# A change to a kernel

A Trainium2 kernel in Tile. Each change is traced through the code before it is run; then its result is given, and at the end why.

## The inputs

From the reference program:

~~~python
D_MODEL = 1024
BATCH = 1
SEQ = 512
DEPTH = 2
N_MIXERS = 2
N_LAYERS_A = (DEPTH + 1) // 2
N_LAYERS_B = DEPTH // 2
A_HEADS = 4
A_QK_DIM = D_MODEL // (2 * A_HEADS)
A_V_DIM = D_MODEL // A_HEADS
A_CHUNK = 128
A_HQ = A_HEADS * A_QK_DIM
A_HV = A_HEADS * A_V_DIM
A_IN_COLS = 2 * A_HQ + 2 * A_HV + 2 * A_HEADS
B_HEADS = 8
B_HEAD_DIM = D_MODEL // (2 * B_HEADS)
B_V_DIM = 2 * B_HEAD_DIM
B_ROT_DIM = B_HEAD_DIM // 4
ROPE_THETA = 500000.0
Q_BLOCK = 128
B_IN_COLS = 3 * D_MODEL
N_EXPERTS = 16
N_GROUPS = 4
EXPERTS_PER_GROUP = N_EXPERTS // N_GROUPS
TOP_K = 2
D_EXPERT = 512
MOE_BLOCK = 128
EPS = 1e-6
kernel_name = "hybrid_mlstm_diffattn_grouped_moe"
_drawn_inputs = setup_inputs
def setup_inputs(seed: int = 0) -> dict:
    key = jax.random.key(seed)
    ks = jax.random.split(key, 24)
    f32 = jnp.float32
    nrm = lambda k, shape, s: jax.random.normal(k, shape, f32) * s
    offs = jax.random.randint(ks[2], (BATCH, 1), 0, 4096, dtype=jnp.int32)
    positions = offs + jnp.arange(SEQ, dtype=jnp.int32)[None, :]
    f_bias = jnp.linspace(3.0, 6.0, A_HEADS, dtype=f32)[None, :] + nrm(ks[8], (N_LAYERS_A, A_HEADS), 0.1)
    i_bias = nrm(ks[9], (N_LAYERS_A, A_HEADS), 0.1)
    return {
        "x": nrm(ks[0], (BATCH, SEQ, D_MODEL), 1.0),
        "c": nrm(ks[1], (BATCH, D_MODEL), 1.0),
        "positions": positions,
        "norm1": 1.0 + nrm(ks[3], (DEPTH, D_MODEL), 0.02),
        "norm2": 1.0 + nrm(ks[4], (DEPTH, D_MODEL), 0.02),
        "w_ada": nrm(ks[5], (DEPTH, D_MODEL, 6 * D_MODEL), 0.5 * D_MODEL ** -0.5),
        "b_ada": nrm(ks[6], (DEPTH, 6 * D_MODEL), 0.02),
        "a_w_in": nrm(ks[7], (N_LAYERS_A, D_MODEL, A_IN_COLS), D_MODEL ** -0.5),
        "a_b_if": jnp.concatenate([i_bias, f_bias], axis=-1),
        "a_h_norm": 1.0 + nrm(ks[10], (N_LAYERS_A, A_HV), 0.02),
        "a_w_out": nrm(ks[11], (N_LAYERS_A, A_HV, D_MODEL), A_HV ** -0.5),
        "b_w_in": nrm(ks[12], (N_LAYERS_B, D_MODEL, B_IN_COLS), D_MODEL ** -0.5),
        "b_q_norm": 1.0 + nrm(ks[13], (N_LAYERS_B, B_HEAD_DIM), 0.02),
        "b_k_norm": 1.0 + nrm(ks[14], (N_LAYERS_B, B_HEAD_DIM), 0.02),
        "b_lam_q1": nrm(ks[15], (N_LAYERS_B, B_HEAD_DIM), 0.1),
        "b_lam_k1": nrm(ks[16], (N_LAYERS_B, B_HEAD_DIM), 0.1),
        "b_lam_q2": nrm(ks[17], (N_LAYERS_B, B_HEAD_DIM), 0.1),
        "b_lam_k2": nrm(ks[18], (N_LAYERS_B, B_HEAD_DIM), 0.1),
        "b_o_norm": 1.0 + nrm(ks[19], (N_LAYERS_B, B_V_DIM), 0.02),
        "b_w_out": nrm(ks[20], (N_LAYERS_B, D_MODEL, D_MODEL), D_MODEL ** -0.5),
        "w_router": nrm(ks[21], (D_MODEL, N_EXPERTS), D_MODEL ** -0.5),
        "router_bias": nrm(ks[22], (N_EXPERTS,), 0.01),
        "moe_w_gu": nrm(ks[23], (DEPTH, N_EXPERTS, D_MODEL, 2 * D_EXPERT), D_MODEL ** -0.5),
        "moe_w_down": nrm(jax.random.fold_in(key, 99), (DEPTH, N_EXPERTS, D_EXPERT, D_MODEL), D_EXPERT ** -0.5),
    }
def setup_inputs(seed=0):
    import zlib
    import numpy as np
    out = dict(_drawn_inputs(seed))
    spreads = {}
    factors = {'norm1': 2.78,
     'a_h_norm': 3.254,
     'b_q_norm': 8.0,
     'b_k_norm': 8.0,
     'b_lam_q1': 2.977,
     'b_lam_k1': 3.399,
     'b_lam_q2': 3.238,
     'b_lam_k2': 4.015,
     'b_o_norm': 5.079}
    for name, (base, spread) in spreads.items():
        noise = np.random.default_rng([zlib.crc32(name.encode()), seed]).standard_normal(out[name].shape)
        drawn = base * np.exp(spread * noise) if base else spread * noise
        out[name] = __import__('jax').numpy.asarray(drawn.astype(out[name].dtype))
    for name, factor in factors.items():
        out[name] = (out[name] * factor).astype(out[name].dtype)
    return out
~~~

## The kernel

This version passes the check below. Parts that the changes do not touch are left out, as marked.

~~~python
import math
from contextlib import ExitStack, nullcontext
from itertools import chain, islice
import numpy as np
import concourse.bass as bass
import concourse.tile as tile
from concourse import mybir
from concourse.bass import ds
from concourse._compat import with_exitstack
F32 = mybir.dt.float32
F32R = mybir.dt.float32r
BF16 = mybir.dt.bfloat16
# ... lines 13 to 15 left out
AX = mybir.AxisListType
PSUM = bass.MemoryType.PSUM
DRAM = bass.MemoryType.DRAM
P = 128
S = 512
D = 1024
NT = S // P
NK = D // P
# ... lines 24 to 41 left out
CS = 64
N_RAW = 4
# ... lines 44 to 52 left out
def trunk(ctx, tc, x, c, positions, norm1, norm2, w_ada, b_ada, a_w_in, a_b_if, a_h_norm, a_w_out,
# ... lines 54 to 56 left out
    V, A, T, G, SP = nc.vector, nc.scalar, nc.tensor, nc.gpsimd, nc.sync
    const = ctx.enter_context(tc.tile_pool(name="const", bufs=1))
    raws = ctx.enter_context(tc.tile_pool(name="raws", bufs=N_RAW))
    wsp = ctx.enter_context(tc.tile_pool(name="wsp", bufs=3))
    small = ctx.enter_context(tc.tile_pool(name="small", bufs=2))
    dram = ctx.enter_context(tc.tile_pool(name="dram", bufs=1, space=DRAM))
# ... lines 63 to 69 left out
    def t_tile(name):
        return ps_t.tile([P, 512], F32, tag="t", name=name)
    queue = []
    clock = [0, 0]
    def later(delay, fn):
        clock[1] += 1
        queue.append((clock[0] + delay * 1.5, clock[1], fn))
    def run_first():
        first = min(queue, key=lambda q: q[:2])
        queue.remove(first)
        first[2]()
    def step(most=2):
        clock[0] += 1
        for _ in range(most):
            if queue and min(q[0] for q in queue) <= clock[0]:
                run_first()
    def drain():
        while queue:
            clock[0] = max(clock[0], min(q[0] for q in queue))
            run_first()
    ordered = tc.keep_in_program_order
    live = {}
    def take(what, most):
        while live.get(what, 0) >= most:
            run_first()
        live[what] = live.get(what, 0) + 1
    def give(what):
        live[what] -= 1
    start = wsp.tile([P, 4, P], F32, tag="whi", name="start")
    crow, vrow, vrow2, jp = start[0:NK, 0], start[:, 1], start[0:16, 2], start[:, 3]
    SP.dma_start(crow, c.rearrange("o (r p) -> (o r) p", p=P))
    xt = []
    for t in range(NT):
        x_t = const.tile([P, D], F32, name=f"x{t}")
        SP.dma_start(x_t, x[0, t * P:(t + 1) * P, :])
        xt.append(x_t)
        if t < 3:
            SP.dma_start((vrow[0:96], vrow[96:112], vrow2)[t],
                         (b_ada, norm1, norm2)[t].rearrange("l (r p) -> (l r) p", p=P))
    def past(dst):
        G.iota(dst, pattern=[[1, P]], base=0, channel_multiplier=-1, allow_small_or_imprecise_dtypes=True)
    ident = const.tile([P, P], F32, name="ident")
    before = const.tile([P, P], BF16, name="before")
    ones_b = const.tile([P, P], BF16, name="ones_b")
    V.memset(ones_b, 1.0)
    ones_f = const.tile([P, P], F32, name="ones_f")
    V.memset(ones_f, 1.0)
    nhalf = const.tile([P, 16], F32, name="nhalf")
    V.memset(nhalf, -0.5)
    past(jp)
    V.tensor_scalar(ident, jp, 0.0, None, op0=ALU.is_equal)
    V.tensor_scalar(before, jp, 0.0, None, op0=ALU.is_gt)
    pc = t_tile("pc")
    T.transpose(pc[:, 0:NK], crow, ident[0:NK, 0:NK])
# ... lines 124 to 129 stand in the diff
    T.transpose(pv[:, 0:112], vrow[0:112, :], ident[0:112, 0:112])
    T.transpose(pv[:, 112:128], vrow2, ident[0:16, 0:16])
    vcol = const.tile([P, P], F32, name="vcol")
    V.tensor_copy(vcol, pv[:, 0:P])
    badc = vcol[:, 0:96].rearrange("p (l j k) -> p l j k", l=2, j=6)
    n1c = vcol[:, 96:112].rearrange("p (l k) -> p l k", l=2)
    n2c = vcol[:, 112:128].rearrange("p (l k) -> p l k", l=2)
    wrt = const.tile([P, NK, NE], F32, name="wrt")
    rbias = const.tile([P, NE], F32, name="rbias")
    eidx = const.tile([P, NE], F32, name="eidx")
    left = const.tile([P, EPG, EPG], F32, name="left")
    jidx = const.tile([P, 16, NE], F32, name="jidx")
    full = const.tile([1, NT, NE], F32, name="full")
    twin = const.tile([CS, P], F32, name="twin")
    hoff = const.tile([P, 1], F32, name="hoff")
    marks = const.tile([P, 2, NT, 2], F32, name="marks")
    gw = const.tile([P, 2, NT], F32, name="gw")
    awr = const.tile([P, NK, NE], F32, name="awr")
    swr = const.tile([P, NE], F32, name="swr")
    slot = const.tile([P, P], F32, name="slot")
    h2ds, yds = [], []
    for l in range(2):
        h2ds.append(dram.tile([S, D], F32, name=f"h2d{l}"))
        yds.append(dram.tile([2 * S, D], F32, name=f"yd{l}"))
    def hold(dst, kt=NK - 1):
        G.tensor_copy(dst, mod[0:dst.shape[0], 0, 0, kt:kt + 1])
    def moe_constants():
        ints = dict(allow_small_or_imprecise_dtypes=True)
        hold(wrt[:, 0, 0:1])
        hold(rbias[:, 0:1])
        SP.dma_start(wrt, w_router.rearrange("(k p) e -> p k e", p=P))
        SP.dma_start(rbias, router_bias.rearrange("(o e) -> o e", o=1).to_broadcast([P, NE]))
        G.iota(eidx, pattern=[[1, NE]], base=0, channel_multiplier=0, **ints)
        G.iota(left, pattern=[[1, EPG], [-1, EPG]], base=0, channel_multiplier=0, **ints)
        V.tensor_scalar(left, left, 0.0, None, op0=ALU.is_gt)
        G.iota(jidx, pattern=[[1, 16], [0, NE]], base=0, channel_multiplier=0, **ints)
        G.iota(full, pattern=[[P, NT], [0, NE]], base=0, channel_multiplier=0, **ints)
        V.tensor_copy(twin[:, 0:CS], ident[0:CS, 0:CS])
        V.tensor_copy(twin[:, CS:], ident[0:CS, 0:CS])
        V.memset(hoff[0:CS], 2.0 * OOB)
        V.memset(hoff[CS:], 2.0 * OOB + 1.0)
        for q in range(2):
            mq = marks[:, q].rearrange("p (k t) c -> p k t c", k=2)
            G.iota(mq[:, :, :, 0], pattern=[[1, 2], [2 * P, 2]], base=4 * P * q - OOB, channel_multiplier=2, **ints)
            G.iota(mq[:, :, :, 1], pattern=[[0, 2], [P, 2]], base=2 * P * q - OOB, channel_multiplier=1, **ints)
        G.iota(slot, pattern=[[1, P]], base=0, channel_multiplier=0, **ints)
    loads, last, act_last = [], [], []
    def load(src, a, n, name, where=None, after=None):
        pool, tag, bufs = where or (raws, "raw", N_RAW)
        raw = pool.tile([P, a, n], F32, tag=tag, name=name, bufs=bufs)
        if after is not None:
            G.tensor_copy(raw[:, 0, 0:1], after)
        with tc.issue_after(last[0].ins) if last else nullcontext():
            loads.append(SP.dma_start(raw, src))
        return raw
    def split(raw, a, n, name, on=V):
        hi = wsp.tile([P, a, n], F32R, tag="whi", name=name + "h")
        lo = wsp.tile([P, a, n], F32R, tag="wlo", name=name + "l", bufs=N_LO)
        A.activation(hi, raw, AF.Copy)
        on.tensor_tensor(lo, raw, hi.bitcast(F32), op=ALU.subtract)
        return hi, lo
    def triple(p0, p1, xh, xl, hi, lo, first, last):
        hi, lo = hi.rearrange("p o n -> p (o n)"), lo.rearrange("p o n -> p (o n)")
        order = [(ps, n, i) for i in range(3) for n, ps in enumerate((p0, p1))]
        for ps, n, i in sorted(order, key=lambda o: o[1]) if last else order:
# ... lines 195 to 231 stand in the diff
            ps = (y_tile, t_tile)[hf](f"rowada{j}{hf}")
            for ch in range(2):
                raw = load(wk(w_ada[0, ch * 512:(ch + 1) * 512, j * D + hf * 512:j * D + (hf + 1) * 512]), 4, 512,
                           f"ada0{j}{hf}{ch}", where[2 * i + ch])
                for k in range(4):
                    T.matmul(ps[k * 32:(k + 1) * 32], cpad[:, ch * 4 + k], raw[:, k], start=ch == 0, stop=ch == 1)
            row = room[0].tile([P, 512], F32, tag="acc", name=f"row0{j}{hf}", bufs=2)
            if i:
                A.activation(row, ps, AF.Copy)
            else:
                V.tensor_copy(row, ps)
            rows.append(row)
        def sums():
            ps = t_tile(f"psada0{hf}")
            for i, row in enumerate(rows[::-1]):
                for k in range(4):
                    T.matmul(ps[:, i * 4 + k:i * 4 + k + 1], row[:, k * P:(k + 1) * P], ones_f[:, 0:1], start=True,
                             stop=True)
            c4 = slice(hf * 4, hf * 4 + 4)
            V.tensor_tensor(mod[:, 0, 0:2, c4], ps[:, 0:8].rearrange("p (a k) -> p a k", a=2), badc[:, 0, 0:2, c4],
                            op=ALU.add)
        return sums
    def modulation_parts(l):
        for i, j in (((0, 2), (0, 3), (0, 4), (0, 5), (1, 0), (1, 1)), ((1, 2), (1, 3), (1, 4), (1, 5)))[l]:
            yield from ada(i, j)
    def modscale(l, j, nrm, name):
        a = small.tile([P, NK], F32, tag="modscale", name=name, bufs=4)
        V.tensor_scalar(a, mod[:, l, j], 1.0, None, op0=ALU.add)
        V.tensor_tensor(a, a, nrm, op=ALU.mult)
        return a
    def rowbcast(dst, col):
        for hf in range(2):
            ps = y_tile("psrow")
            for k in range(4):
                T.transpose(ps[:, k * P:(k + 1) * P], col[:, hf * 4 + k:hf * 4 + k + 1].to_broadcast([P, P]), ident)
            A.activation(dst[:, hf * 512:(hf + 1) * 512], ps, AF.Copy)
    def rstd_of(src, ncol, count, name, pows=[]):
        r = small.tile([P, ncol], F32, tag=f"rstd{ncol}", name=name, bufs=4)
        V.tensor_scalar(r, src, 1.0 / count, EPS, op0=ALU.mult, op1=ALU.add)
        pows.append(G.tensor_tensor(r, r, nhalf[:, 0:ncol], op=ALU.pow))
        return r
    def normed_T(l, t, pool, junk, dst, rows, bank):
        ss = small.tile([P, 1], F32, tag="ss", name=f"ss{l}{t}", bufs=4)
        A.activation(junk, xt[t], AF.Square, accum_out=ss)
        r = rstd_of(ss, 1, D, f"r{l}{t}")
        ps = [bank(f"hT{l}{t}{hf}") for hf in range(2)]
        for kt in range(NK):
            T.transpose(ps[kt // 4][:, kt % 4 * P:(kt % 4 + 1) * P], xt[t][:, kt * P:(kt + 1) * P], ident)
        row = rows[t // 2][:, t % 2 * P:(t % 2 + 1) * P]
        T.transpose(row, r.to_broadcast([P, P]), ident)
        rrow = pool.tile([P, P], F32, tag="rot", name=f"rrows{l}{t}", bufs=2)
        A.activation(rrow, row, AF.Copy)
        for hf in range(2):
            V.tensor_tensor(dst[:, hf * 4:hf * 4 + 4], ps[hf].rearrange("p (k t) -> p k t", k=4),
                            rrow[:, None, :].to_broadcast([P, 4, P]), op=ALU.mult)
# ... lines 287 to 292 left out
    def scale_of(l, k4):
        a1 = small.tile([P, 4], F32, tag="modscale", name=f"a1_{l}{k4.start}", bufs=4)
        V.tensor_scalar(a1, mod[:, l, 1, k4], 1.0, None, op0=ALU.add)
        V.tensor_tensor(a1, a1, n1c[:, l, k4], op=ALU.mult)
        return [a1[:, k:k + 1] for k in range(4)]
    def in_parts(hi, lo, x):
        A.activation(hi, x, AF.Copy)
        V.tensor_tensor(lo, x, hi.bitcast(F32), op=ALU.subtract)
    def modulated(xT, h, hf):
        a1 = scale_of(0, slice(hf * 4, hf * 4 + 4))
        for k in range(4):
            x, sh = xT[:, hf * 4 + k], mod[:, 0, 0, hf * 4 + k:hf * 4 + k + 1]
            V.tensor_scalar(x, x, a1[k], sh, op0=ALU.mult, op1=ALU.add)
            in_parts(*channels(h, hf * 4 + k), x)
    def modulated_tokens(x, h, t, a1):
        for kt in range(NK):
            sh = mod[:, 1, 0, kt:kt + 1]
            if kt % 2:
                V.tensor_scalar(x[:, kt], x[:, kt], a1[kt], sh, op0=ALU.mult, op1=ALU.add)
            else:
                A.activation(x[:, kt], x[:, kt], AF.Identity, scale=a1[kt], bias=sh)
            if kt % 4 == 3:
                in_parts(*(p[:, kt - 3:kt + 1] for p in tokens(h, t)), x[:, kt - 3:kt + 1])
    def half_to_T(row, hf, dhi, dlo, name):
        ps = t_tile(name)
        for k in range(4):
            kt = hf * 4 + k
            T.transpose(ps[:, k * P:(k + 1) * P], row[:, kt * P:(kt + 1) * P], ident)
        pv3 = ps.rearrange("p (k t) -> p k t", k=4)
        A.activation(dhi, pv3, AF.Copy)
        V.tensor_tensor(dlo, pv3, dhi.bitcast(F32), op=ALU.subtract)
    def rows_to_T(row, dhi, dlo, name):
        for hf in range(2):
            half_to_T(row, hf, *(d[:, hf * 4:hf * 4 + 4] for d in (dhi, dlo)), f"{name}{hf}")
    def strip(w, col0, name, mix, n=512, first=None):
        a = 1024 // n
        for k0 in range(0, NK, 2 * a):
            raw = load(wk(w[k0 * P:(k0 + 2 * a) * P, col0:col0 + n]), 2 * a, n, f"{name}w{k0}",
                       first and first[k0 // (2 * a)])
            for k in (0, a):
                yield k0 + k, split(raw[:, k:k + a], a, n, f"{name}s{k0 + k}", G if name in ("qk0", "b00") else V)
                next(mix, None)
    def proj_rows(at, w, col0, evac, name, mix, n=512, by_token=False):
        ps = [mm_tile(f"{name}p{t}")[:, 0:n] for t in range(NT)]
        def products(t, kt0, hi, lo):
            a = 1024 // n
            for k in range(a):
                kt = kt0 + k
                xh, xl = at(t, kt)
                T.matmul(ps[t], xh, hi[:, k], start=kt == 0, stop=False)
                T.matmul(ps[t], xh, lo[:, k], start=False, stop=False)
                T.matmul(ps[t], xl, hi[:, k], start=False, stop=kt == NK - 1)
            if kt0 + a == NK:
                evac(t, ps[t])
            step()
        if by_token:
            parts = list(strip(w, col0, name, mix, n))
            for t in range(NT):
                for kt0, (hi, lo) in parts:
                    products(t, kt0, hi, lo)
        else:
            for kt0, (hi, lo) in strip(w, col0, name, mix, n):
                for t in range(NT):
                    products(t, kt0, hi, lo)
    def proj_cols(hs, w, col0, evac, name, mix, first=None):
        ps = [mm_tile(f"{name}p{h}") for h in range(4)]
# ... lines 359 to 370 left out
    def out_proj(l, half, grow, h, turned, w_out, kept, mods, done):
        ts = (2 * half, 2 * half + 1)
        ps = {(t, n): mm_tile(f"po{l}{t}{n}") for t in ts for n in range(2)}
        parts = {}
        def products(t, kt):
            while (t, kt) not in turned:
                run_first()
            triple(ps[t, 0], ps[t, 1], *(p[:, kt] for p in tokens(h, t)), *parts[kt], kt == 0, kt == NK - 1)
            if kt == NK - 1:
                for n in range(2):
                    cols = slice(n * 512, (n + 1) * 512)
                    if half == 0:
                        V.tensor_tensor(ps[t, n], ps[t, n], grow[:, cols], op=ALU.mult)
                    V.tensor_tensor(xt[t][:, cols], xt[t][:, cols], ps[t, n], op=ALU.add)
                done(t)
            step()
        for ch in range(4):
            if half == 0:
                kept.append(load(wk(w_out[ch * 256:(ch + 1) * 256, :]), 2, D, f"wo{l}{ch}"))
            raw = kept[ch]
            for k in range(2):
                kt = ch * 2 + k
                parts[kt] = split(raw[:, k:k + 1], 1, D, f"wos{l}{half}{kt}")
                if half == 0:
                    G.tensor_tensor(raw[:, k], raw[:, k], grow, op=ALU.mult)
                if kt < NK - 3:
                    for t in ts:
                        products(t, kt)
                if k:
                    next(mods, None)
        for t in ts:
            for kt in range(NK - 3, NK):
                products(t, kt)
    def mlstm(outer, mods):
        w_in = a_w_in[0]
        h = operand(outer, [P, 4, S], "a")
        at = lambda t, kt: [x[:, t * P:(t + 1) * P] for x in channels(h, kt)]
        with ExitStack() as st:
            soon = st.enter_context(tc.tile_pool(name="soon0", bufs=1))
            pool = st.enter_context(tc.tile_pool(name="mls", bufs=1))
            room[0:2] = soon, 2
            xT = pool.tile([P, NK, S], F32, tag="xnT", name="xnT0")
            rows = [y_tile(f"rrow0{i}") for i in range(2)]
            for t in range(NT):
                normed_T(0, t, pool, pool.tile([P, D], F32, tag="xn", name=f"sq0{t}"), xT[:, :, t * P:(t + 1) * P], rows, mm_tile)
# ... lines 416 to 430 left out
            SP.dma_start(wg_raw, wk(w_in[:, 3072:3080]))
            bif = pool.tile([P, 2 * AH], F32, name="bif")
            hn = pool.tile([P, D], F32, name="hn")
            later(12, moe_constants)
# ... lines 435 to 438 left out
            def gates_split():
# ... lines 440 to 442 left out
                SP.dma_start(hn, a_h_norm[0:1, :].to_broadcast([P, D]))
                wg = pool.tile([P, NK, 4 * AH], F32R, name="wg")
                G.tensor_copy(wg[:, :, 0:8], wg_raw)
                G.tensor_tensor(wg[:, :, 8:16], wg_raw, wg[:, :, 0:8].bitcast(F32), op=ALU.subtract)
                later(8, lambda: gates_logits(wg))
            def gates_logits(wg):
                psg = t_tile("psg")
# ... lines 450 to 454 left out
                A.activation(gT, psg[0:16], AF.Copy)
                later(2, lambda: gates_turn(gT))
            def gates_turn(gT):
                ps = t_tile("psgT")
                for t in range(NT):
                    T.transpose(ps[:, t * 16:t * 16 + 16], gT[:, t * P:(t + 1) * P], ident[0:16, 0:16])
# ... lines 461 to 475 left out
                later(7, lambda: gates_sums(ig, lf))
            def gates_sums(ig, lf):
                psb = t_tile("psb")
                lf2 = lf.rearrange("p t h -> p (t h)")
                T.matmul(psb[:, 0:NCH], upto_f, lf2, start=True, stop=True)
                T.matmul(psb[:, NCH:2 * NCH], ones_f, lf2, start=True, stop=True)
# ... lines 482 to 484 left out
                later(3, gates_rows)
            def gates_rows():
                psa = t_tile("psa")
                T.transpose(psa[0:NCH, 0:P], av.rearrange("p t h -> p (t h)"), ident)
# ... lines 489 to 492 left out
                later(3, lambda: gates_cols(cm))
            def gates_cols(cm):
                psm = t_tile("psm")
                T.transpose(psm[:, 0:NCH], cm, ident[0:NCH, 0:NCH])
                T.transpose(psm[:, NCH:2 * NCH], cm[:, P - 1:P].to_broadcast([NCH, P]), ident[0:NCH, 0:NCH])
# ... lines 498 to 513 left out
                A.activation(enm, enm, AF.Exp, scale=-1.0)
# ... lines 515 to 517 left out
            for j, dst, scale in ((0, qT, 1.0), (1, kT, 128.0 ** -0.5)):
                proj_cols(h, w_in, j * 512,
                          lambda h, ps, dst=dst, scale=scale: A.activation(dst[:, h], ps, AF.Copy, scale=scale),
# ... lines 521 to 525 left out
            later(8, lambda: attention_constants(pool))
            hrows = [pool.tile([P, 2, D], F32, tag="h8", name=f"hrow{q}", bufs=2) for q in range(2)]
# ... lines 528 to 533 left out
            cs = [slice(i * P, (i + 1) * P) for i in range(NT)]
            sTs, qis, ready, kw = {}, {}, {}, {}
            def prep(g, i):
                hs = (2 * g, 2 * g + 1)
                ps = t_tile(f"nm{g}{i}")
                for n, h in enumerate(hs):
                    T.transpose(ps[:, n * P:(n + 1) * P], nm[:, i, h:h + 1].to_broadcast([P, P]), ident)
                    if i:
                        T.transpose(ps[:, (2 + n) * P:(3 + n) * P], ie[:, i, h:h + 1].to_broadcast([P, P]), ident)
# ... lines 543 to 545 left out
                if i:
                    qis[g, i] = pool.tile([P, 2, P], F32, tag="qi", name=f"qi{g}{i}", bufs=2)
                    V.tensor_tensor(qis[g, i], ps[:, 2 * P:].rearrange("p (h t) -> p h t", h=2),
                                    qT[:, 2 * g:2 * g + 2, cs[i]], op=ALU.mult)
                for n, h in enumerate(hs):
                    A.activation(dT[:, n], dT[:, n], AF.Exp, bias=av[:, i, h:h + 1])
                py = y_tile(f"s{g}{i}")
                for n, h in enumerate(hs):
                    T.matmul(py[:, n * P:(n + 1) * P], kT[:, h, cs[i]], qT[:, h, cs[i]], start=True, stop=True)
                sTs[g, i] = pool.tile([P, 2, P], F32, tag="sT", name=f"sT{g}{i}", bufs=3)
                V.tensor_tensor(sTs[g, i], py[:, 0:2 * P].rearrange("p (h t) -> p h t", h=2), dT, op=ALU.mult)
            def kprep(g, i):
                take("kws", 2)
                kw[g, i] = kws[len(kw) % 2]
                ps = t_tile(f"k{g}{i}")
                for n in range(2):
                    T.transpose(ps[:, n * P:(n + 1) * P], kT[:, 2 * g + n, cs[i]], ident)
# ... lines 563 to 565 left out
            def numer(g, i):
                num = nums[i]
                for n in range(2):
# ... lines 569 to 573 left out
                    A.activation(num[:, n], pn[:, 0:ADV + 1], AF.Copy)
# ... lines 575 to 580 left out
                for n in range(2):
                    junk = pool.tile([P, ADV], BF16, tag="jk", name=f"jk{i}{n}", bufs=1)
                    A.activation(junk, num[:, n, 0:ADV], AF.Square, scale=r[:, n:n + 1], accum_out=ss[:, n:n + 1])
# ... lines 584 to 604 left out
            def pair(g):
                for i in range(NT):
                    later(1 + 4 * i, lambda i=i: prep(g, i))
                    later(5 + 4 * i, lambda i=i: numer(g, i))
                    if i < NT - 1:
                        later(2 + 4 * i, lambda i=i: kprep(g, i))
                        later(6 + 4 * i, lambda i=i: update(g, i))
            def evac_v(t, ps, s):
                A.activation(va[:, t, 2 * s:2 * s + 2, 0:ADV], ps.rearrange("p (h d) -> p h d", h=2), AF.Copy)
# ... lines 614 to 618 left out
            for s in range(2):
                proj_rows(at, w_in, 1024 + s * 512, lambda t, ps, s=s: evac_v(t, ps, s), f"v{s}",
# ... lines 621 to 623 left out
                proj_rows(at, w_in, 2048 + s * 512, lambda t, ps, s=s: evac_o(t, ps, s), f"o{s}",
# ... lines 625 to 629 left out
            for t in range(NT):
                if t < 2:
                    rows_to_T(hrow(t), *tokens(h2, t), f"ht{t}")
                else:
                    later(3 * t - 3, lambda t=t: rows_to_T(hrow(t), *tokens(h2, t), f"ht{t}"))
# ... lines 635 to 665 left out
    def attention_constants(pool):
        sin, cos = rope_tables(pool)
        lamv = pool.tile([P, 4, BHD], F32, name="lamv")
        for i, v in enumerate((b_lam_q1, b_lam_k1, b_lam_q2, b_lam_k2)):
# ... lines 670 to 672 left out
        nlam = const.tile([P, 1], F32, name="nlam")
        for i in range(2):
            V.tensor_tensor(lamv[:, 2 * i], lamv[:, 2 * i], lamv[:, 2 * i + 1], op=ALU.mult)
            V.tensor_reduce(lam2[:, i:i + 1], lamv[:, 2 * i], axis=AX.X, op=ALU.add)
# ... lines 677 to 679 left out
        onr = const.tile([P, 1], F32, name="onr")
# ... lines 681 to 683 left out
        for nm, w in (("q", b_q_norm), ("k", b_k_norm)):
# ... lines 685 to 687 left out
            wc = const.tile([P, 1], F32, name=f"wc{nm}")
# ... lines 689 to 692 left out
            tab = const.tile([P, NT, 2 * R2], F32, name=f"tab{nm}")
# ... lines 694 to 699 left out
            tabs.append(tab)
            wcol.append(wc)
        att.extend((nlam, onr))
    def attention(outer, mods):
# ... lines 704 to 706 left out
        at = lambda t, kt: [p[:, kt] for p in tokens(h, t)]
        with ExitStack() as st:
            soon = st.enter_context(tc.tile_pool(name="soon1", bufs=1))
            pool = st.enter_context(tc.tile_pool(name="att", bufs=1))
            room[0:2] = soon, 1
# ... lines 712 to 717 left out
            G.memset(maskW[:, 0:S - P], 0.0)
            past(maskW[:, S - P:])
            V.tensor_scalar(maskW[:, S - P:], maskW[:, S - P:], 0.0, NEG, op0=ALU.is_gt, op1=ALU.mult)
            a1 = scale_of(1, slice(0, 4)) + scale_of(1, slice(4, 8))
            rows = [y_tile(f"rrow1{i}") for i in range(2)]
            for t in range(NT):
                x = pool.tile([P, NK, P], F32, tag=f"orow{t}", name=f"xnT1{t}")
                normed_T(1, t, pool, soon.tile([P, D], F32, tag="acc", name=f"sq1{t}"), x, rows, mm_tile if t % 2 else t_tile)
# ... lines 726 to 730 left out
            def evac_qk(t, ps, dst, tab, wc, h0, nh):
# ... lines 732 to 736 left out
                A.activation(row, ps, AF.Copy)
                A.activation(sq, row, AF.Square)
                V.tensor_reduce(ss, sq.rearrange("p (g d) -> p g d", g=ng), axis=AX.X, op=ALU.add)
# ... lines 740 to 748 left out
                def turn():
                    give("qrow")
                    pt = t_tile("qkT")[:, 0:n]
                    for h in range(nh):
                        T.transpose(pt[:, h * P:(h + 1) * P], row[:, h * P:(h + 1) * P], ident)
                    A.activation(heads_of(dst, h0, nh)[:, :, t * P:(t + 1) * P],
                                 pt.rearrange("p (h t) -> p h t", h=nh), AF.Copy, scale=wc)
                later(6, turn)
            def scores(j, h):
# ... lines 758 to 762 left out
                for cc in range(2):
# ... lines 764 to 768 left out
                    V.tensor_tensor_reduce(p[:, 0:n], ps[:, 0:n], maskW[:, S - n:S], scale=1.0, scalar=NEG,
                                           op0=ALU.add, op1=ALU.max, accum_out=mx[:, cc:cc + 1])
                    pr.append(p)
                    V.tensor_scalar(mx[:, cc:cc + 1], mx[:, cc:cc + 1], -0.125, None, op0=ALU.mult)
                    A.activation(p[:, 0:n], p[:, 0:n], AF.Exp, scale=0.125, bias=mx[:, cc:cc + 1],
# ... lines 774 to 779 left out
                later(5, lambda: probs_T(j, h, p0, mx))
            def probs_T(j, h, p0, mx):
# ... lines 782 to 784 left out
                pt = t_tile(f"aT{j}{h}")
                for kb in range(j + 1):
                    T.transpose(pt[:, kb * P:(kb + 1) * P], p0[:, kb * P:(kb + 1) * P], ident)
                aT = pool.tile([P, S], F32, tag="aT", name=f"aTs{j}{h}", bufs=2)
                A.activation(aT[:, 0:n], pt[:, 0:n], AF.Copy)
                later(2, lambda: values(j, h, aT, mx))
            def values(j, h, aT, mx):
                give("aT")
                give("mx")
                po = t_tile(f"o{j}{h}")
# ... lines 795 to 797 left out
                A.activation(orow[j][:, h], po[:, 0:P], AF.Copy, scale=mx[:, 4:5])
# ... lines 799 to 802 left out
                if pending[j, h0] == 0:
                    later(1, lambda: heads_norm(j, h0, nh))
            o2 = []
            def heads_norm(j, h0, nh):
# ... lines 807 to 809 left out
                if o2:
                    later(3, lambda: heads_turn(j, h0, nh))
                else:
                    turns.append((j, h0, nh))
            def heads_turn(j, h0, nh):
# ... lines 815 to 817 left out
                ps = t_tile(f"oT{j}{h0}")
                for k in range(nh):
                    T.transpose(ps[:, k * P:(k + 1) * P], orow[j][:, h0 + k], ident)
                o32 = pool.tile([P, S], F32, tag="aT", name="o32", bufs=2)[:, 0:n]
                A.activation(o32, ps[:, 0:n], AF.Copy, scale=onr)
                o3 = o32.rearrange("p (k t) -> p k t", k=nh)
                hi, lo = (p[:, h0:h0 + nh] for p in tokens(o2[0], j))
                A.activation(hi, o3, AF.Copy)
                V.tensor_tensor(lo, o3, hi.bitcast(F32), op=ALU.subtract)
                turned.update((j, h0 + k) for k in range(nh))
            def heads(js, hs, gap):
                for n, (j, h) in enumerate((j, h) for j in js for h in hs):
                    later(1 + gap * n, lambda j=j, h=h: scores(j, h))
            for h0, nh in ((0, 2), (2, 2), (4, 2), (6, 2)):
                for i, dst in enumerate((qTs, kTs)):
                    proj_rows(at, w_in, i * D + h0 * P,
                              lambda t, ps, dst=dst, i=i: evac_qk(t, ps, dst, tabs[i], wcol[i], h0, nh), f"b{i}{h0}",
                              mods if h0 else iter(()), nh * P, h0 == 0)
                proj_rows(at, w_in, 2 * D + h0 * P,
                          lambda t, ps: A.activation(heads_of(vs, h0, nh)[:, :, t * P:(t + 1) * P],
                                                  ps.rearrange("p (h d) -> p h d", h=nh), AF.Copy), f"bv{h0}",
# ... lines 839 to 842 left out
            o2.append(operand(outer, [P, 2, NK, P], "o2"))
            heads((0, 1), (6, 7), 2)
            for turn in sorted(turns):
                later(1, lambda turn=turn: heads_turn(*turn))
# ... lines 847 to 849 left out
    def ranks(pool, dst, v, n):
# ... lines 851 to 853 left out
        V.tensor_tensor(eq, other, own, op=ALU.is_equal)
        V.tensor_tensor(gt, other, own, op=ALU.is_gt)
        V.tensor_tensor(eq, eq, left[:, None].to_broadcast(shape), op=ALU.mult)
        V.tensor_tensor(gt, gt, eq, op=ALU.add)
        V.tensor_reduce(dst, gt, axis=AX.X, op=ALU.add)
    def route(l, ahead, pool, h2d):
        a2 = modscale(l, 4, n2c[:, l], f"a2_{l}")
        arow, srow = (pool.tile([P, D], F32, name=n) for n in ("arow", "srow"))
        V.tensor_tensor(awr, wrt, a2[:, :, None].to_broadcast([P, NK, NE]), op=ALU.mult)
        pss = y_tile("pssw")
        for kt in range(NK):
            T.matmul(pss[:, 0:NE], mod[:, l, 3, kt:kt + 1].to_broadcast([P, P]), wrt[:, kt], start=kt == 0,
                     stop=kt == NK - 1)
        V.tensor_copy(swr, pss[:, 0:NE])
        for n, (row, col) in enumerate(((arow, a2), (srow, mod[:, l, 3]))):
            if l:
                rowbcast(row, col)
            else:
                later(4 + 2 * n, lambda row=row, col=col: rowbcast(row, col))
# ... lines 873 to 882 left out
        dyn = slice(NS, NE)
        ohb = pool.tile([P, NT, NE], BF16, name="ohb")
        xgs = [ahead.tile([P, D], F32, name=f"xg{i}") for i in range(2)]
        cols = ahead.tile([P, 3, NE], F32, name="cols")
        rk = ahead.tile([P, ND], F32, name="rank")
        sums = cols[:, 0:2].rearrange("p c e -> p (c e)")
# ... lines 889 to 892 left out
        def tile_done(t):
            h2 = pool.tile([P, D], F32, name=f"h2{t}") if t < 2 else xgs[t - 2]
            xT = pool.tile([P, NK, P], F32, tag="h2T", name=f"x2T{t}", bufs=2)
            ss = small.tile([P, 1], F32, tag="ss", name=f"sse{l}{t}", bufs=4)
            A.activation(xT.rearrange("p k t -> p (k t)"), xt[t], AF.Square, accum_out=ss)
            before = pows[-1:]
            rst[t] = rstd_of(ss, 1, D, f"re{l}{t}", pows)
            for n in range(2):
                cols = slice(n * 512, (n + 1) * 512)
                with tc.issue_after((pows[-1] if n else before[0]).ins) if n or before else nullcontext():
                    G.tensor_tensor(h2[:, cols], xt[t][:, cols], arow[:, cols], op=ALU.mult)
            later(1, lambda: turn(t, xT, h2))
        def turn(t, xT, h2):
            for hf in range(2):
                ps = (t_tile if t < 2 else mm_tile)(f"x2T{t}{hf}")
                for k in range(4):
                    kt = hf * 4 + k
                    T.transpose(ps[:, k * P:(k + 1) * P], xt[t][:, kt * P:(kt + 1) * P], ident)
                if hf or t > 1:
                    A.activation(xT[:, hf * 4:hf * 4 + 4], ps.rearrange("p (k t) -> p k t", k=4), AF.Copy)
                else:
                    V.tensor_copy(xT[:, 0:4], ps.rearrange("p (k t) -> p k t", k=4))
            later(1, lambda: logits(t, xT, h2))
        def logits(t, xT, h2):
# ... lines 917 to 923 left out
            later(4, lambda: rows(t, h2))
        def rows(t, h2):
            V.scalar_tensor_tensor(h2, h2, rst[t], srow, op0=ALU.mult, op1=ALU.add)
            G.dma_start(h2d[t * P:(t + 1) * P, :], h2)
        def choose(q):
# ... lines 929 to 941 left out
            V.tensor_reduce(gs.rearrange("p t g -> p (t g)"), pairs, axis=AX.X, op=ALU.max)
# ... lines 943 to 950 left out
            later(1 if q else 8, lambda: place(q, sc, oh))
        def place(q, sc, oh):
# ... lines 953 to 970 left out
            V.tensor_reduce(pk[:, q], tmp4, axis=AX.X, op=ALU.add)
            hot = small.tile([P, 4, P], F32R, tag="sel", name="hot", bufs=1)
# ... lines 973 to 983 left out
            later(1, lambda: weigh(q, sc, oh, tmp, hot))
            if q:
                order()
        def order():
# ... lines 988 to 995 left out
            V.tensor_reduce(rk, perm, axis=AX.X, op=ALU.add)
# ... lines 997 to 1003 left out
            V.tensor_reduce(nb, over.rearrange("p b e -> p (b e)"), axis=AX.X, op=ALU.add)
            V.tensor_copy(past, nb)
        def by_rank(work):
# ... lines 1007 to 1013 left out
            V.tensor_reduce(idf, turned, axis=AX.X, op=ALU.add)
# ... lines 1015 to 1019 left out
            V.tensor_reduce(byrank, moved, axis=AX.X, op=ALU.add)
# ... lines 1021 to 1027 left out
        def weigh(q, sc, oh, tmp, hot):
# ... lines 1029 to 1031 left out
            V.tensor_reduce(w, tmp4, axis=AX.X, op=ALU.add)
# ... lines 1033 to 1039 left out
            V.tensor_reduce(eid[:, q], tmp4, axis=AX.X, op=ALU.add)
# ... lines 1041 to 1048 left out
            else:
                held.append(psg)
        return tile_done, by_rank, xgs, lst, lstd, ids, gates, rows2, twins, count, exc, past, pk, eid
    def overflow_blocks(pool, count, exc, trip):
# ... lines 1053 to 1055 left out
        V.tensor_scalar(nb, exc, 0.0, None, op0=ALU.is_gt)
# ... lines 1057 to 1059 left out
        V.tensor_tensor_scan(cum, ones_f[:, 0:NE], nb, 0.0, op0=ALU.mult, op1=ALU.add)
# ... lines 1061 to 1063 left out
        V.tensor_reduce(eb[:, 0], le, axis=AX.X, op=ALU.add)
        V.tensor_tensor(le, le, nb[:, None, :].to_broadcast([P, 16, NE]), op=ALU.mult)
        V.tensor_reduce(eb[:, 1], le, axis=AX.X, op=ALU.add)
# ... lines 1067 to 1071 left out
        V.tensor_reduce(mine, eb, axis=AX.X, op=ALU.add)
        off = pool.tile([P, 1], F32, name="off")
        V.tensor_tensor(cum, count, exc, op=ALU.subtract)
        V.scalar_tensor_tensor(cum, eidx, mine[:, 0:1], cum, op0=ALU.is_equal, op1=ALU.mult)
        V.tensor_reduce(off, cum, axis=AX.X, op=ALU.add)
        V.scalar_tensor_tensor(off, mine[:, 1:2], float(P), off, op0=ALU.mult, op1=ALU.add)
        return mine, off
    def sequence(l, ids):
        at = {}
# ... lines 1081 to 1096 left out
    class Prefetch:
# ... lines 1098 to 1103 left out
        def more(self, n=1, after=None):
            for part in islice(self.parts, n):
                held = self.n >= self.first_row
                last[:] = loads[-1:] if held else last
                raw = load(part, 2, D, f"we{self.n}", self.slots[self.n % len(self.slots)], after)
# ... lines 1109 to 1116 left out
    def moe(l, pool, grow, fetch, by_rank, xgs, lst, lstd, ids, gates, rows2, twins, count, exc, past, pk, eid):
# ... lines 1118 to 1138 left out
        def gate_up_few(state, part, chunks, nm, meanwhile=None):
            (x,), pgu = state
            for ch in chunks:
                raw = part(ch)
# ... lines 1143 to 1163 left out
        def project_down_few(aT, part, nm):
            py = y_tile("py" + nm)
            for ch in range(2):
                raw = part(ch)
# ... lines 1168 to 1195 left out
        def to_tokens(banks, t, yo, sel, first, last):
            for hf in range(2):
                at = slice(hf * CS, (hf + 1) * CS)
# ... lines 1199 to 1207 left out
        def weights(ch):
            fetch.step()
            raw = fetch.ready.pop(0)
            return lambda k: raw[:, k:k + 1]
        def gate_up(state, part, chunks, nm, meanwhile=None):
# ... lines 1213 to 1215 left out
            for ch in chunks:
                raw = part(ch)
# ... lines 1218 to 1242 left out
        def project_down(ahi, alo, part, nm):
            py = [y_tile("py0" + nm), y_tile("py1" + nm)]
            for ch in range(2):
                raw = part(ch)
# ... lines 1247 to 1259 left out
        def block(e, b, nm):
            msk = pool.tile([P, 8], F32, tag="msk", name="msk")
            mk = pool.tile([P, 8, 3], F32, tag="mk", name="mk")
            at = pool.tile([P, 8], F32, tag="at", name="at")
# ... lines 1264 to 1284 left out
        def overflow():
# ... lines 1286 to 1289 left out
            with tc.For_i(0, nblk, 1):
# ... lines 1291 to 1305 left out
                def product(ps, xs, w):
                    for kt, x in enumerate(xs):
                        raw = part(w, kt)
# ... lines 1309 to 1347 left out
        for hf in range(2):
# ... lines 1349 to 1418 left out
    def layer(l, w_out, st):
        if True:
# ... lines 1421 to 1437 left out
            with tc.tile_pool(name=f"rt{l}", bufs=1, side="right") as pool:
# ... lines 1439 to 1465 left out
def kernel(**inputs):
# ... lines 1467 to 1470 left out
    for name in _INS:
        a = np.ascontiguousarray(inputs[name])
        arrays[f"in_{name}_dram"] = a
        args.append(nc.dram_tensor(f"in_{name}_dram", a.shape, mybir.dt.from_np(a.dtype), kind="ExternalInput").ap())
    for i, (shape, dtype) in enumerate(_OUTS):
        dt = mybir.dt.from_np(np.dtype(dtype))
        args.append(nc.dram_tensor(f"out_{i}_dram", shape, dt, kind="ExternalOutput").ap())
# ... lines 1478 to 1482 left out
~~~

## The check

Each version is built for the chip and then run in the instruction-level simulator with its race detector on. The run must end, and the outputs must be finite and agree with the reference within bounds. A version can fail by a data race, a semaphore race, a deadlock, NaN or inf, wrong values, a read of memory that it has not written, or a refusal by the build. The simulator fills memory that was never written with NaN and refuses most reads of bytes that still belong to an earlier tile. Tile gives a tile its slot at its first write; tiles of one tag take their slots in the order in which the code first writes them, while other ready work may be reordered; a deadlock over slots is found when the kernel is built. The race detector takes semaphore waits and drains, with what follows from them, as order. Queue order serves between TensorE's matmuls and transposes, except in the row-tile case below; on another engine it does not order a compute instruction's write after an earlier compute instruction's read, whatever the distance. It also counts as data races, when nothing orders them, two engines on one PSUM bank and 32-partition quadrant, reads included; two matmuls from different row tiles of one tiling mode into one bank and quadrant; and two Pool instructions in which different Q7 cores both read or both write the same 16 partitions, the cores being counted from each operand's start partition. A wait on an engine's compute instruction covers its earlier compute instructions. Most reads of SBUF or PSUM bytes last written under another tensor's name are refused, padding included.

## Change 1, to the kernel above

~~~diff
--- before.py
+++ after.py
@@ -124,6 +124,10 @@
     cact = const.tile([P, NK], F32, name="cact")
     A.activation(cact, pc[:, 0:NK], AF.Silu)
     cpad = wsp.tile([P, NK, 32], F32, tag="wlo", name="cpad", bufs=N_LO)
+    halves = const.tile([P, 2], F32, name="halves")
+    V.memset(halves, 0.0)
+    for hf in range(2):
+        V.memset(halves[hf * 64:hf * 64 + 64, hf:hf + 1], 1.0)
     V.memset(cpad, 0.0)
     V.tensor_copy(cpad[:, :, 0], cact)
     pv = t_tile("pv")
@@ -195,37 +199,42 @@
             w = (hi, lo, hi)[i][:, n * 512:(n + 1) * 512]
             T.matmul(ps, (xh, xh, xl)[i], w, start=first and i == 0, stop=last and i == 2)
     wk = lambda w: w.rearrange("(k p) n -> p k n", p=P)
-    room = [None, 2, []]
+    room, both = [None, 2, []], []
     mod = const.tile([P, 2, 6, NK], F32, name="mod")
     def ada(l, j):
         if room[2]:
             room[2].pop()()
-        acc = room[0].tile([P, D], F32, tag="acc", name=f"acc{l}{j}", bufs=room[1])
-        for ch in range(4):
-            raw = load(wk(w_ada[l, ch * 256:(ch + 1) * 256, j * D:(j + 1) * D]), 2, D, f"ada{l}{j}{ch}")
-            for k in range(2):
-                kt = ch * 2 + k
-                if kt == 0:
-                    A.activation(acc, raw[:, k], AF.Copy, scale=cact[:, kt:kt + 1])
-                elif k == 0 and l == 0:
-                    V.scalar_tensor_tensor(acc, raw[:, k], cact[:, kt:kt + 1], acc, op0=ALU.mult, op1=ALU.add)
-                else:
-                    A.activation(raw[:, k], raw[:, k], AF.Copy, scale=cact[:, kt:kt + 1])
-                    G.tensor_tensor(acc, acc, raw[:, k], op=ALU.add)
-            if ch == 3:
+        if (l, j) in ((0, 2), (1, 2)):
+            both[:] = [room[0].tile([P, D], F32, tag="acc", name=f"acc{l}{j}", bufs=room[1])]
+            V.memset(both[0][:, 512:768], 0.0)
+            V.tensor_copy(both[0][:, 512:768].rearrange("p (k c) -> p k c", k=NK)[:, :, 0], cact)
+        acc, cp = both[0][:, 0:512], both[0][:, 512:768].rearrange("p (k c) -> p k c", k=NK)
+        def products(n, raws):
+            ps = t_tile(f"rowada{l}{j}{n}")
+            for i, raw in enumerate(raws):
+                for hf in range(2):
+                    for k in range(2):
+                        at = (hf * 2 + k) * 32
+                        T.matmul(ps[at:at + 32], cp[:, (2 * n + i) * 2 + k], raw[:, k, hf * 512:(hf + 1) * 512],
+                                 start=i == 0, stop=i == 1)
+            if n == 0:
+                A.activation(acc, ps, AF.Copy)
+            else:
+                V.tensor_tensor(acc, acc, ps, op=ALU.add)
                 room[2].append(lambda: ada_sums(l, j, acc))
                 later(3, lambda: room[2] and room[2].pop()())
+        raws = []
+        for ch in range(4):
+            raws.append(load(wk(w_ada[l, ch * 256:(ch + 1) * 256, j * D:(j + 1) * D]), 2, D, f"ada{l}{j}{ch}"))
+            if ch % 2:
+                later(3, lambda n=ch // 2, two=raws[-2:]: products(n, two))
             yield
-    def column_sums(dst, accs, name):
-        for i, acc in enumerate(accs):
-            ps = t_tile(f"{name}{i}")
-            for k in range(4):
-                T.transpose(ps[:, k * P:(k + 1) * P], acc[:, k * P:(k + 1) * P], ident)
-            V.tensor_reduce(dst[:, i], ps.rearrange("p (k n) -> p k n", k=4), axis=AX.X, op=ALU.add)
     def ada_sums(l, j, acc):
-        cs = small.tile([P, 2, 4], F32, tag="cs", name=f"cs{l}{j}", bufs=2)
-        column_sums(cs, (acc[:, 0:512], acc[:, 512:]), f"psada{l}{j}")
-        V.tensor_tensor(mod[:, l, j], cs.rearrange("p a k -> p (a k)"), badc[:, l, j], op=ALU.add)
+        ps = t_tile(f"psada{l}{j}")
+        for k in range(4):
+            T.matmul(ps[:, 2 * k:2 * k + 2], acc[:, k * P:(k + 1) * P], halves, start=True, stop=True)
+        V.tensor_tensor(mod[:, l, j].rearrange("p (h k) -> p h k", h=2), ps[:, 0:NK].rearrange("p (k h) -> p h k", h=2),
+                        badc[:, l, j].rearrange("p (h k) -> p h k", h=2), op=ALU.add)
     def ada_half(hf, where):
         rows = []
         for i, j in enumerate((1, 0)):
~~~

### Trace

1. The diff in order.
   - Hunk 1 adds `halves`, a [128, 2] F32 const tile. It is cleared, then column 0 gets 1.0 on partitions 0-63 and column 1 gets 1.0 on partitions 64-127.
   - Hunk 2 adds the list `both`.
   - `ada` now keeps one "acc" tile per group of parts. Columns 0:512 are the accumulator and columns 512:768 a padded copy of `cact`.
   - The elementwise products become TensorE matmuls into a "t" bank, deferred with `later(3, ...)`. "raw" tiles therefore live longer.
   - `column_sums` goes, with its "cs" tile, transposes and reduces. `ada_sums` becomes four matmuls against `halves`.

2. `halves`: three VectorE memsets, starting at partitions 0, 0 and 64. The whole tile is written at setup, long before `ada_sums` reads it. The later memsets overlap the first on the same engine, and Tile records that write-after-write dependence. This closes.

3. Are all bytes of `cp` written before use? `V.memset(both[0][:, 512:768], 0.0)` covers 256 columns, which is NK*32. The copy then puts `cact` in column 0 of each group of 32. Both happen at j=2 of each layer. `modulation_parts` orders are (0,2),(0,3),(0,4),(0,5),(1,0),(1,1) and (1,2)..(1,5), so each sequence starts with a fresh tile. Parts (1,0) and (1,1) use the first tile. Columns 768:1024 are never written, and no printed line reads them.

4. Matmul shapes. `cp[:, kt]` is [128, 32], the moving operand is [128, 512], and the output is `ps[at:at + 32]`, with `at` = 0, 32, 64, 96.
   - First trip, n=0, i=0: kt 0 and 1, quadrants 0-1 for hf=0 and 2-3 for hf=1, all with start.
   - i=1: kt 2 and 3, no start, into the same quadrants.
   - Last trip, n=1: kt 4..7.
   The question is whether one start wipes another quadrant's sum. The Trainium skill's PSUM page says the zero region is the bank times the quadrants written, so each quadrant keeps its own group. All operands use 128 rows: these are column tiles, never different row tiles. The output is 512 fp32, exactly one bank.

5. Numbers. Row 32q of `ps` carries the partial sum, and the other rows are zero because 31 of the 32 stationary columns are zero. n=0 copies all 128 partitions into `acc`; n=1 adds, with one PSUM input. The final matmul gives column 2k+h = the sum over partitions 64h..64h+63 of `acc[:, k*128+m]`, which is channel h*512 + k*128 + m. The destination view `(h k)` and the source view `(k h) -> p h k` put it at kt = 4h+k. `badc` is viewed the same way. Each of the four matmuls is a complete group in disjoint columns, so later starts clear bits but not data. Values agree.

6. Closures: `n=ch // 2, two=raws[-2:]` are bound as defaults, giving chunks 0,1 and then 2,3. `raws` is local to each generator, and so are `acc`, `cp`, `l` and `j`.

7. Can `products(j+1, 0)` overwrite `acc` before `ada_sums(j)` is traced? Let chunk 3 of j come at clock T.
   - `products(j,1)` is due at T+4.5 and runs at T+5 when the queue is not backed up. Sums are then due at T+9.5.
   - A 512-wide strip in `proj_rows` has four `step()` calls between `next(mix)` calls. Chunk 0 of j+1 comes at T+4, chunk 1 at T+8, and `products(j+1,0)` is due at T+12.5. Sums come first.
   - 256-wide strips also give one next per four steps, so the spacing holds.
   - `run_first` from `take` follows the same key order, and an early `products(j,1)` only makes its sums earlier.
   The margin is about three ticks. A backlog at two tasks per step in the attention phase could eat it, but the full set of tasks there is not printed.

8. The by-token path lists a whole strip with no step, which would place several chunks at one clock. In the printed q/k calls the flag is `h0 == 0`, exactly where the mix is `iter(())`. The value strip's last arguments are left out. If its first strip took chunks 0 and 1 together, the pair would still be aligned and would precede everything else.

9. "raw" slots, four of them. A 512-wide strip loads S0, c0, c1, S1, c2, c3. c2 takes S0's slot after its splits. c3 can take c0's slot, freed by `products(0)`, which waits for c0, c1, `cp` and a "t" bank. No cycle arises here.
   In `out_proj` half 0, `kept` holds wo0..wo3. If a part ran there, its chunks would compete with wo0..wo3 for the four slots, a possible cycle. Does a part remain by then? Layer 0 has 24 chunks, and six 512-wide strips at four nexts each take up to 24 if both `proj_cols` strips receive the mix. Layer 1 has 16 chunks, and the strips of h0 = 2, 4, 6 offer 18 if the value strips share the mix. The mix arguments for several strips are left out, but the counts fit exhaustion before `out_proj`.

10. "acc" slots: in soon1 the four `sq1` tiles are written before (1,2) starts, and nothing reads them later, so the single slot passes on. In soon0 there are two slots; `ada_half` rows are consumed by `sums`, and `both` holds one slot afterwards. No printed tile of this tag competes.

11. Is `mod` late for a reader? Sums now come roughly five ticks later than before. `route` reads `mod[:, 0, 4]` and layer 1's `scale_of` reads `mod[:, 1, 1]`. The drains before those points lie in left-out lines. The work is queued like the other tasks, so a drain would run products and then sums. Nothing printed shows an early read.

12. Weighing: arithmetic, quadrants, first writes and slots close on printed lines. The riskiest new access is the shared `acc`, overwritten by `A.activation(acc, ps, AF.Copy)`; it is closed by the four steps between `next(mix)` calls against the delay of 4.5 ticks. The remaining risks are a slot cycle in `out_proj` if chunks spill over, and a flipped order under backlog. The forecast is that the version passes.

Verdict before the run: it passes the check (chance of passing: 69 in 100).

### Result

The version passed the check.

## Why change 1 passed

A near version failed with a data race:

~~~text
PsumBankConflict: PSUM bank conflict (core 0): PE WRITE(psada02_736) and the earlier PE WRITE(psada02_736) both use PSUM bank 6, partitions 0-31, and nothing orders them: the earlier instruction is PE instruction #316 and engine PE is only synchronized with PE instructions through #293. PSUM collision: two Tensor Engine matmuls from different row tiles (stationary operands at SBUF partitions 0 and 64, tiling mode 64x128) write the same PSUM bank quadrant (partitions 0-127 and 0-127) without ordering. The PE array runs different row tiles of one tiling mode concurrently; on trn2 this is NRT error 1004 (PSUM_COLLISION) at 4 or more fp32 columns per matmul and silently wrong sums at 1-2 columns [cut]
~~~

From that version to this one (the hunks that bear on the fault; 2 others are left out):

~~~diff
--- before.py
+++ after.py
@@ -125,4 +125,8 @@
     A.activation(cact, pc[:, 0:NK], AF.Silu)
     cpad = wsp.tile([P, NK, 32], F32, tag="wlo", name="cpad", bufs=N_LO)
+    halves = const.tile([P, 2], F32, name="halves")
+    V.memset(halves, 0.0)
+    for hf in range(2):
+        V.memset(halves[hf * 64:hf * 64 + 64, hf:hf + 1], 1.0)
     V.memset(cpad, 0.0)
     V.tensor_copy(cpad[:, :, 0], cact)
@@ -225,9 +233,7 @@
         ps = t_tile(f"psada{l}{j}")
         for k in range(4):
-            for hf in range(2):
-                at = slice(hf * 64, hf * 64 + 64)
-                T.matmul(ps[:, hf * 4 + k:hf * 4 + k + 1], acc[at, k * P:(k + 1) * P], ones_f[at, 0:1], start=True,
-                         stop=True)
-        V.tensor_tensor(mod[:, l, j], ps[:, 0:NK], badc[:, l, j], op=ALU.add)
+            T.matmul(ps[:, 2 * k:2 * k + 2], acc[:, k * P:(k + 1) * P], halves, start=True, stop=True)
+        V.tensor_tensor(mod[:, l, j].rearrange("p (h k) -> p h k", h=2), ps[:, 0:NK].rearrange("p (k h) -> p h k", h=2),
+                        badc[:, l, j].rearrange("p (h k) -> p h k", h=2), op=ALU.add)
     def ada_half(hf, where):
         rows = []
~~~

The place most likely to break is the final sum in `ada_sums`. `acc` holds the first 512 channels in partitions 0-63 and the second 512 in 64-127, so each half must be summed separately, here into one PSUM tile.

The near version cut the contraction instead: `acc[at, k * P:(k + 1) * P]` with `at = slice(hf * 64, hf * 64 + 64)`. Its stationary operands therefore started at partitions 0 and 64, two row tiles, and both wrote all 128 partitions of `psada02`. The message names exactly that: "stationary operands at SBUF partitions 0 and 64, tiling mode 64x128", bank 6, nothing ordering the pair.

The passing version contracts over all 128 partitions: `T.matmul(ps[:, 2 * k:2 * k + 2], acc[:, k * P:(k + 1) * P], halves, start=True, stop=True)`. The zeros in `halves` select the half, so no second row tile exists, and queue order serves between these matmuls. The regrouped views of `ps`, `mod` and `badc` put column 2k+h at channel block 4h+k.

The rule comes from the message and from the Trainium skill's PSUM page: different row tiles of one tiling mode may not write one bank and quadrant at once. The matmuls in `products` all contract over 128 partitions, and their tile positions differ only in output quadrant, so they are column tiles.

On a chip. No chip run of this version is shown, and a pass in the simulator leaves that open.

The trace in hindsight. The forecast was right. Step 4 states the deciding distinction for `products`: "All operands use 128 rows: these are column tiles, never different row tiles." Step 5 gives the layout of the four final matmuls, whose operands `acc[:, ...]` and `halves` also span 128 partitions, but does not restate the row-tile point there. Recounted, columns 512:768 are 8 × 32, and output 2k+h reaches channel block 4h+k. 

Steps 7, 8, 9 and 11 leaned on left-out tasks, mix arguments and drains. The pass settles, for the simulator, the doubts about an overwritten `acc`, a slot cycle in `out_proj` and an early read of `mod`.

To carry over. When matmuls summing separate partition ranges share a PSUM bank and quadrant, check where each stationary operand starts: slices at partitions 0 and 64 are different row tiles and, in one tiling mode, collide unless something orders them, while a full 128-partition contraction against a 0/1 selector stays one row tile.
